# A change to a kernel

A Trainium2 kernel in raw Bass. Each change is traced through the code before it is run; then its result is given, and at the end why.

## The inputs

From the reference program:

~~~python
D_MODEL = 2048
BATCH = 1
SEQ = 256
DEPTH = 2
N_HEADS_MLA = 8
QK_NOPE_DIM = 128
QK_ROPE_DIM = 64
V_HEAD_DIM = 128
Q_LORA_RANK = 512
KV_LORA_RANK = 256
D_MLA = N_HEADS_MLA * V_HEAD_DIM
ROPE_THETA = 10000.0
Q_BLOCK = 128
POOL_WINDOWS = (2, 4, 8, 16)
N_POOL_GROUPS = 4
POOL_GROUP_DIM = 128
D_POOL = N_POOL_GROUPS * POOL_GROUP_DIM
N_CONV_HEADS = 4
CONV_HEAD_DIM = 128
D_CONV = N_CONV_HEADS * CONV_HEAD_DIM
CONV_WIDTH = 3
D_MIX = D_MLA + D_POOL + D_CONV
SPLIT_SIZES = (Q_LORA_RANK, KV_LORA_RANK, QK_ROPE_DIM, D_MLA, D_POOL, D_POOL, D_CONV, D_CONV, D_CONV, D_CONV)
D_IN_PROJ = sum(SPLIT_SIZES)
LN_EPS = 1e-5
RMS_EPS = 1e-6
DEEPNORM_ALPHA = (2 * DEPTH) ** 0.25
DEEPNORM_BETA = (8 * DEPTH) ** -0.25
DEPTH_2 = 1
HEAD_DIM = D_MODEL // 16
FOX_HEADS = 6
SWA_HEADS = 6
SWA_KV_HEADS = 2
MEM_HEADS = 4
MEM_LEN = 256
WINDOW = 128
D_FF = 5632
EPS = 1e-6
NEG_INF = -1e30
FOX_W = FOX_HEADS * HEAD_DIM
SWA_Q_W = SWA_HEADS * HEAD_DIM
MEM_W = MEM_HEADS * HEAD_DIM
def setup_inputs(seed=0):
    out = dict(first_inputs(seed))
    for name, value in second_inputs(seed + 1).items():
        if name != "x":
            out[name + "_2"] = value
    return out
def setup_inputs(seed=0):
    import zlib
    import numpy as np
    out = dict(_drawn_inputs(seed))
    spreads = {}
    factors = {'emb_ln_g': 4.604,
     'emb_ln_b': 4.037,
     'q_norm_g': 8.0,
     'kv_norm_g': 8.0,
     'pool_scale': 3.94,
     'b_out': 18.048,
     'ln_g': 3.582,
     'ln_b': 2.944,
     'ffn1_norm_2': 6.46,
     'mix_norm_2': 6.278,
     'mem_norm_2': 8.0,
     'fox_q_gain_2': 8.0,
     'fox_k_gain_2': 8.0,
     'swa_q_gain_2': 8.0,
     'swa_k_gain_2': 8.0,
     'swa_sinks_2': 31.352,
     'mem_q_gain_2': 8.0,
     'mem_k_gain_2': 8.0,
     'ffn2_norm_2': 7.394}
    for name, (base, spread) in spreads.items():
        noise = np.random.default_rng([zlib.crc32(name.encode()), seed]).standard_normal(out[name].shape)
        drawn = base * np.exp(spread * noise) if base else spread * noise
        out[name] = __import__('jax').numpy.asarray(drawn.astype(out[name].dtype))
    for name, factor in factors.items():
        out[name] = (out[name] * factor).astype(out[name].dtype)
    return out
~~~

## The kernel

This version passes the check below. Parts that the changes do not touch are left out, as marked.

~~~python
from contextlib import ExitStack
import numpy as np
import concourse.bass as bass
from concourse import mybir
F32 = mybir.dt.float32
F32R = mybir.dt.float32r
I32 = mybir.dt.int32
ALU = mybir.AluOpType
ACT = mybir.ActivationFunctionType
AX = mybir.AxisListType
P = 128
D = 2048
S = 256
KT = D // P
TB = S // P
DEPTH = 2
HEADS = 8
ROPE = 64
QLAT, KVLAT = 512, 256
KQ, KKV = QLAT // P, KVLAT // P
# ... lines 21 to 24 left out
FOX, SWA, SWA_KV, MEM = 6, 6, 2, 4
# ... lines 26 to 31 left out
QUAD = 32
# ... lines 33 to 39 stand in the diff
HEAD_SCALE = 128 ** -0.5
# ... lines 41 to 49 left out
def _column(name, width):
# ... lines 51 to 57 stand in the diff
        ("forget", FOX), ("sinks", SWA), ("inv_freq", 1), ("rope_sign", 1), ("count", max(WINDOWS)),
        ("fold", FOX), ("ident", P), ("ones", P), ("upto", TB * S), ("causal", TB * S), ("dist", TB * S)):
    _column(_name, _width)
NPAR = sum(w for _, w in COLUMNS)
class Region:
    def __init__(self, name, slabs, pieces, tiles, groups):
# ... lines 64 to 70 stand in the diff
            Region(f"uk{layer}", 1, (8, 8), 8, 8), Region(f"uv{layer}", 2, (4, 4), 2 * TB, 2),
# ... lines 72 to 78 stand in the diff
                        Region("nat1", 4, (8, 8), TB, 2), Region("mixout", KT, (8, 8), KT, 2)]
# ... lines 80 to 85 left out
    s = t = g = pairs = lows = units = ups = wides = 0
# ... lines 87 to 99 stand in the diff
                       if r.name.startswith(n)), "tile")
        r.layer = int(r.name[-1]) if r.name[-1].isdigit() else 0
        r.array = {"in_": "w_in", "lat": "w_lat", "uq": "w_uq", "uk": "w_uk", "uv": "w_uv", "pool": "w_pool", "out": "w_out",
                   "mem": "w_mem", "nat0": "w_first", "nat": "w_nat", "heads": "w_heads", "mixout": "w_mixout",
                   "up1": "w_up1", "up2": "w_up2", "wide1": "w_wide1", "wide2": "w_wide2", "down1": "w_down1",
                   "down2": "w_down2"}[
                       next(n for n in ("in_", "lat", "uq", "uk", "uv", "pool", "out", "mem", "nat0", "nat", "heads",
                                        "mixout", "up1", "up2", "wide1", "wide2", "down1", "down2") if r.name.startswith(n))]
        r.a0 = used.get(r.array, 0)
# ... lines 109 to 127 left out
REG = {r.name: r for r in REGIONS}
# ... lines 129 to 142 left out
RAW = 4
TURNED = 4
SPLIT = 2
# ... lines 146 to 149 left out
    at = r.g0 + (s - r.s0) * r.groups
# ... lines 151 to 158 left out
GAIN_OF = {"mix": ("mix_g", "wide11"), "ffn2": ("ffn2_g", "mixout")}
# ... lines 160 to 166 stand in the diff
LATE_VALUES = (1, 6)
# ... lines 168 to 177 left out
MIX_ORDER = [(2, 0, 1, 3)] * DEPTH + [(0, 1, 2, 3)]
def layer_steps(layer):
    steps = {}
    def put(slot, *step):
        for name, first in (("lat", 0), ("in_a", LATS), ("uq", 16), ("uk", 20), ("uv", 21), ("in_b", 23), ("in_c", 31),
                            ("pool", 33), ("in_d", 34), ("out", 48)):
            r = REG[f"{name}{layer}"]
            if first <= slot < first + r.n:
                steps.setdefault((r.name, slot - first), []).append(step)
    if layer == 0:
        put(9, "tables")
        put(15, "clear_key")
# ... lines 190 to 195 stand in the diff
    put(8, "lat_copy", layer, 1)
    for n, cut in enumerate(zip(LAT_MOVES, LAT_MOVES[1:])):
# ... lines 198 to 214 left out
    put(48 + 4, "shift", ln)
# ... lines 216 to 223 stand in the diff
    return steps
def mix_steps():
    steps = {}
    def put(slot, *step):
        where = (("nat0", slot) if slot < 8 else ("heads", slot - 8) if slot < 28 else ("nat1", slot - 28)
                 if slot < 32 else ("mixout", slot - 32))
        steps.setdefault(where, []).append(step)
# ... lines 231 to 258 left out
    def put(r, slot, *step):
        if slot >= r.n:
            r, slot = REGIONS[REGIONS.index(r) + 1], slot - r.n
        steps.setdefault((r.name, slot), []).append(step)
# ... lines 263 to 291 left out
def build(nc, t):
    with ExitStack() as ctx:
        cursor = [(nc.sbuf_base + 31) // 32 * 32]
        def at(name, shape, dt, offset=None):
# ... lines 296 to 300 left out
        raw = at("raw", [P, RAW, 16 * P], F32)
        high = at("high", [P, SPLIT, 16 * P], F32R)
        low = at("low", [P, SPLIT, 16 * P], F32R)
# ... lines 304 to 306 left out
        x_tok = at("x_tok", [P, TB, D], F32, x_at)
        memk = at("memk", [P, MEM, S], F32)
        rope_late = at("rope_late", [P, HEADS // 2, S], F32R, cursor[0] - 4 * S * MEM)
        memv = at("memv", [P, TB, MEM * P], F32)
# ... lines 311 to 324 left out
        lat = at("lat", [P, 8, S], F32, work)
# ... lines 326 to 342 left out
        memh = at("memh", [P, KT // 2, 2 * S], F32R, memh_at)
        mem_b = at("mem_b", [P, KT // 2, 2 * S], F32, memh_at)
# ... lines 345 to 347 left out
        up = at("up", [P, S], F32)
# ... lines 349 to 359 left out
        stage = at("stage", [P, TB, 2 * S], F32)
# ... lines 361 to 365 left out
        unit = at("unit", [P, 1], F32)
        cos = at("cos", [P, S], F32)
        sin = at("sin", [P, S], F32)
        par = at("par", [P, NPAR], F32)
# ... lines 370 to 388 left out
        sums = bank("sums", [P, 2 * S])
        def sem(name):
            return ctx.enter_context(nc.semaphore(name))
        loaded = [sem(f"loaded{i}") for i in range(RAW)]
# ... lines 393 to 396 left out
        products = sem("products")
# ... lines 398 to 406 stand in the diff
            sem(n) for n in ("mem_tok_in", "mem_h", "mem_l", "mem_var", "mem_root", "mem_scaled", "mem_normed", "mem_turned"))
# ... lines 408 to 416 left out
# ... lines 417 to 423 stand in the diff
# ... lines 424 to 434 left out
        scores_done, shifted, exps, probs, turns, turned_s, mixed, head_out = (
            sem(n) for n in ("scores_done", "shifted", "exps", "probs", "turns", "turned_s", "mixed", "head_out"))
# ... lines 437 to 440 left out
        first_half = sem("first_half")
# ... lines 442 to 446 left out
        def p_(name, i=0, n=1):
            o, w = AT[name]
            assert i + n <= w
            return par[:, o + i:o + i + n]
# ... lines 451 to 455 left out
        def walk(eng, slot, between, chain=None):
# ... lines 457 to 476 left out
        def val(base, per, i):
            return base if i is None else i.reg * (per * i.fours) + base
# ... lines 479 to 530 left out
        spare = (scale_a, scale_b, scale_c)
        affine = [affine_ab[:, n, :] for n in range(4)]
        def affine_to(ln, j, m):
            return x[:, tile_in_bank(ln, j, m), :] if ln == "ln1" else affine[j % 4][:, m * S:(m + 1) * S]
# ... lines 535 to 543 left out
# ... lines 544 to 550 stand in the diff
# ... lines 551 to 590 left out
        def bank_of(r, tile):
            if r.name[:3] == "mem" and tile >= TB:
                return (flat(turn_ps[:, :, :]), sums[:, :])[tile % TB]
            return acc_of(r, r.t0 + tile)
# ... lines 595 to 678 left out
# ... lines 679 to 698 stand in the diff
                if r.name[:4] == "in_b" and k == 1:
                    eng.wait_ge(stored, REG[f"uk{r.layer}"].t0)
                    for a in range(0, P, ROPE // 2):
                        b = a ^ (ROPE // 2)
                        eng.dma_start(rope_b[a:a + ROPE // 2, :, :], q[b:b + ROPE // 2, HEADS:, :]).then_inc(swapped, 16)
                if r.name == "in_a0" and k == 7:
                    eng.wait_ge(residual_done, 1)
# ... lines 706 to 713 stand in the diff
                    eng.dma_start(rows[:, :, :], t["rows"][r.layer, :, :, :]).then_inc(rows_in, 16)
                if r.name == "lat0" and k == 3:
                    eng.dma_start(pos[:, :], t["positions"]).then_inc(pos_in, 16)
# ... lines 717 to 727 left out
        def _(eng):
# ... lines 729 to 735 left out
            def product_natural(bank_, still, hi, lo, b, start, stop):
                xh, xl = still[:, b * P:(b + 1) * P], still[:, S + b * P:S + (b + 1) * P]
                eng.matmul(bank_, xh, hi, start=start, stop=False)
                eng.matmul(bank_, xl, hi, start=False, stop=False)
                return eng.matmul(bank_, xh, lo, start=False, stop=stop)
# ... lines 741 to 748 left out
            def slot(r, k, i):
# ... lines 750 to 758 left out
                pos_ = s % SPLIT
                def piece_ready(piece):
# ... lines 761 to 767 stand in the diff
                    elif four_banks(r):
                        eng.wait_ge(stored, max(r.t0 + tile - 3, REG[f"in_a{r.layer}"].t0 + 8 + (r.t0 + tile) % 2))
                        eng.wait_ge(lat_out, 2 * r.layer + 2)
                    elif r.name[:4] == "in_b" and tile < 2:
                        eng.wait_ge(stored, r.t0 + tile - 3)
                    elif r.name[:4] == "in_d" and tile == 0:
                        eng.wait_ge(stored, REG[f"in_c{r.layer}"].t0 + 1)
                    elif r.name == "nat0":
                        eng.wait_ge(wide_out, 2 * (r.wide0 - (tile < 2)))
                    elif r.name == "heads" and tile < 2:
                        eng.wait_ge(stored, r.t0 + tile - 3)
                    elif last_in(r, r.t0 + tile):
                        eng.wait_ge(shifted, TB * HEADS * (r.layer + 1))
                    elif r.name[:3] == "out" and tile < 2:
                        eng.wait_ge(stored, r.t0 - 1)
                    elif r.kind == "down" and tile < 2:
                        eng.wait_ge(wide_out, 2 * r.wide0 - 2)
                    elif r.name == "mixout" and tile < 2:
                        eng.wait_ge(shifted, TB * (MLA_ALL + FOX0 + FOX))
                    elif r.name == "mixout" and tile < 4:
                        eng.wait_ge(stored, r.t0)
                    elif r.t0 + tile >= 2:
                        eng.wait_ge(stored, val(r.t0 + tile - 1, per, i))
                    return bank_of(r, tile) if r.kind == "natural" else acc_of(r, r.t0 + tile)
# ... lines 792 to 796 left out
                if r.name in TOGETHER and k == 0:
                    banks = bank_free(0, 4), bank_free(1, 4)
                    order = [(b, n) for cut in ((0, 8), (8, 12), (12, KT)) for n in range(2) for b in range(*cut)]
                    for b, n in order:
# ... lines 801 to 810 left out
                        if n:
                            if b == KT - 1:
                                last.then_inc(products, 2)
                        elif b % 8 == 7:
# ... lines 815 to 820 stand in the diff
# ... lines 821 to 825 left out
                    per = pieces_of(r, k)[0] // 4
                    last_row = KT - 1 if r.up else CT - 1
                    for piece in range(2):
                        piece_ready(piece)
# ... lines 830 to 835 stand in the diff
                                w = slice(at_, at_ + 512)
# ... lines 837 to 908 left out
                elif r.kind == "uv":
                    piece_ready(0)
                    piece_ready(1)
                    for b in range(TB):
# ... lines 913 to 917 left out
                        last.then_inc(products, 1)
                else:
                    group, q_ = natural_at(r, k)
# ... lines 921 to 928 stand in the diff
                            a = bank_free(tile, 0) if q_ == 0 and piece == 0 else bank_of(r, tile)
                            for c in range(2 * piece, 2 * piece + 2):
                                w = slice(c * 512, (c + 1) * 512)
                                kt = 4 * q_ + c
# ... lines 933 to 940 stand in the diff
# ... lines 941 to 946 left out
            def latents(r, k):
                s, pos_ = r.s0 + k, (r.s0 + k) % SPLIT
                unit, name = int(k >= 4), split_norm(r.name)
# ... lines 950 to 956 stand in the diff
                    rows_ = range(first_row + per * piece, first_row + per * piece + per)
# ... lines 958 to 963 left out
                    if k == 0 and piece == 0:
                        for b in range(TB):
                            for row in rows_:
                                eng.wait_ge(split_h, split_count(name, row))
                                bank_, xh, xl, hi, lo = part(b, row)
# ... lines 969 to 975 stand in the diff
                            bank_, xh, xl, hi, lo = part(b, row)
# ... lines 977 to 982 left out
# ... lines 983 to 989 stand in the diff
                    eng.wait_ge(wide_out, 2 * (r.wide0 + u - 1))
                else:
                    eng.wait_ge(stored, val(r.t0 + 4 * (u - 1), 4, i))
# ... lines 993 to 1097 left out
            def turn_chunk(name, c):
                n = LAYER_NORMS.index(name)
                if name == "emb" and c == 0:
                    eng.wait_ge(par_in, 16)
                if name == "emb":
                    if c > 1:
                        eng.wait_ge(z_pool, TB * (c - 1))
                    else:
                        eng.wait_ge(z_done, TB + c)
                        if c:
                            eng.wait_ge(z_second, c)
                else:
                    eng.wait_ge(z_done, 5 * n - 2 + c + TB)
                    if c:
                        eng.wait_ge(z_second, 3 * n - 2 + c)
                for j in (2 * c, 2 * c + 1):
                    if j >= 4:
                        eng.wait_ge(split_l, split_count(name, 4 * (c - 2) + 3))
                    for m in range(2):
                        for b in range(TB):
                            kt = tile_in_bank(name, j, m)
                            last = eng.transpose(turn_banks[j % 4][:, m * S + b * P:m * S + (b + 1) * P],
# ... lines 1120 to 1142 stand in the diff
            def slot(r, k, i):
# ... lines 1144 to 1210 left out
            def natural_out(r, k, tile, prod_):
                if r.quiet:
                    return
                T, b = r.t0 + tile, tile % TB
                if r.kind == "natural" and b == 0:
                    eng.wait_ge(first_half, natural_groups(r, tile))
                else:
                    eng.wait_ge(products, prod_)
                wait_staged(eng, r, tile)
                scale = 1.0
# ... lines 1221 to 1229 stand in the diff
                eng.activation(dummy[:, :], ones[:, 0:1], ACT.Sqrt)
# ... lines 1231 to 1248 left out
            def layer_norm(name, fill):
                n, r = LAYER_NORMS.index(name), REG[AFTER_NORM[name]]
                if name == "emb":
# ... lines 1252 to 1266 stand in the diff
                    split_high(0, fill, 2, None)
# ... lines 1268 to 1287 stand in the diff
                        if name != "ln1" and j >= 4:
                            eng.wait_ge(split_l, split_count(name, 2 * (j - 4) + 1))
                        for m in range(2):
                            kt = tile_in_bank(name, j, m)
# ... lines 1292 to 1298 stand in the diff
                            if kt % 2:
# ... lines 1300 to 1305 left out
                    eng.activation(xs[:, 2 * j - 2:2 * j, 0:S], halves_of(affine[(j - 1) % 4]), ACT.Copy).then_inc(split_h, 2)
# ... lines 1307 to 1321 stand in the diff
                eng.activation(z[:, 1, w], token_major(name)[:, 1, w], ACT.Identity, bias=ln_bias[:, 1:2], scale=ln_inv[:, 1:2])\
# ... lines 1323 to 1330 left out
            def do(kind, *a):
# ... lines 1332 to 1350 left out
                                   mem_sq[:, 4 * b + c:4 * b + c + 1])
# ... lines 1352 to 1360 stand in the diff
# ... lines 1361 to 1493 left out
            def between(name):
                if mix_split(name) is not None:
                    n = mix_split(name)
                    for c in MIX_ORDER[n][2:]:
# ... lines 1498 to 1505 stand in the diff
# ... lines 1506 to 1534 left out
        def _(eng):
            chain = Chain(eng, dve_order)
            step_ = chain.step
            def split_low(piece, r, k, i):
                s = r.s0 + k
                n, at_ = widths_of(r, k)[piece], piece * widths_of(r, k)[0]
                w = slice(column_of(r, piece), column_of(r, piece) + n)
                eng.wait_ge((highs_a, highs_b)[piece], val(s + 1, 4, i))
                eng.tensor_tensor(low[:, s % SPLIT, w], raw[:, s % RAW, at_:at_ + n], high[:, s % SPLIT, w].bitcast(F32),
                                  ALU.subtract).then_inc((lows_a, lows_b)[piece], 1)
# ... lines 1545 to 1594 left out
            def store(r, k, i, tile, per):
# ... lines 1596 to 1608 left out
                def done(ins, and_wait=False):
                    ins.then_inc(stored, 1 + (r.spare if tile == r.tiles - 1 else 0))
                    if and_wait:
                        eng.wait_ge(stored, val(T + 1, per, i))
                if r.name[:3] == "out":
                    b, w = tile % TB, slice(512 * (tile // TB), 512 * (tile // TB + 1))
# ... lines 1615 to 1624 stand in the diff
                    wait_staged(eng, r, tile)
# ... lines 1626 to 1633 stand in the diff
                    xt = x[:, KT - TAIL_TILES + tile, :]
                    ins = eng.scalar_tensor_tensor(out=xt, in0=first, scalar=0.5, in1=xt, op0=ALU.mult, op1=ALU.add)
# ... lines 1636 to 1645 left out
                elif r.kind == "pool":
                    eng.wait_ge(gated, gates_done(r.layer, 8 + tile))
                    ins = eng.scalar_tensor_tensor(out=mix[:, 8 + tile, :], in0=pool_bank(r, tile),
# ... lines 1649 to 1651 left out
                elif r.name[:4] == "in_d" and tile % 4 == 0:
                    done(eng.tensor_tensor(branch[:, 2, :], first, second, ALU.add), True)
                    g = (tile + 3) // 4
                    ins = eng.tensor_tensor(mix[:, 12 + g, :], mix[:, 12 + g, :], branch[:, 2, :], ALU.mult)
# ... lines 1656 to 1670 left out
# ... lines 1671 to 1680 stand in the diff
                    eng.tensor_scalar(ln_offset, ln_total[:, 0:TB], -1.0 / D, None, ALU.mult)
# ... lines 1682 to 1963 left out
            def shifted_scores(n):
# ... lines 1965 to 1979 left out
                for b in range(TB):
# ... lines 1981 to 1989 left out
                    else:
                        ins = eng.scalar_tensor_tensor(out=to, in0=dist[:, b, 0:w], scalar=-slope, in1=from_,
# ... lines 1992 to 2013 left out
            def z_chunk(name, c):
                w = slice(512 * c, 512 * (c + 1))
# ... lines 2016 to 2023 stand in the diff
                    ins = eng.tensor_reduce(ln_sums[:, n:n + 1], x_tok[:, b, 512 * c:512 * (c + 1)], AX.X, ALU.add)
                    if c == 0:
                        step_(ins)
                        eng.tensor_scalar(ln_shift[:, b:b + 1], ln_sums[:, n:n + 1], -1.0 / 512, None, ALU.mult)\
                            .then_inc(x_first, 1)
                        eng.wait_ge(x_first, b + 1)
                step_(ins)
            def lows_of(name, j):
# ... lines 2032 to 2038 left out
                for m in range(2):
                    kt = tile_in_bank(name, j, m)
                    eng.tensor_scalar(affine_to(name, j, m), turn_banks[j % 4][:, m * S:(m + 1) * S], p_(g, o_ + kt),
# ... lines 2042 to 2048 stand in the diff
                    return
                for i in (j - 1, j):
                    eng.wait_ge(split_h, split_count(name, 2 * i + 1))
                    w = slice(2 * i, 2 * i + 2)
                    eng.tensor_tensor(xs[:, w, S:2 * S], halves_of(affine[i % 4]), xs[:, w, 0:S].bitcast(F32), ALU.subtract)\
# ... lines 2054 to 2064 stand in the diff
                    z_chunk(name, 1)
                    split_low(0, fill, 2, None)
                    split_low(1, fill, 2, None)
                    z_chunk(name, 2)
# ... lines 2069 to 2099 stand in the diff
                    step_(eng.tensor_scalar(neg_sink[:, :], p_("sinks", 0, SWA), -1.0, None, ALU.mult))
                    eng.wait_ge(wf_in, 16)
# ... lines 2102 to 2119 left out
        self.eng, self.sem, self.n, self.i, self.per = eng, sem, 0, None, 0
    def enter(self, i, r):
        self.i, self.per, self.start = i, 0, self.n
# ... lines 2123 to 2133 left out
def _rows(w, per, width):
    k, n = w.shape
    a = w.reshape(k // P // per, per, P, n // width, width).transpose(3, 0, 2, 1, 4)
    return np.ascontiguousarray(a).reshape(-1, P, per * width)
# ... lines 2138 to 2141 left out
def layout(inp):
# ... lines 2143 to 2147 left out
    half = ROPE // 2
# ... lines 2149 to 2161 left out
    per = P + ROPE
# ... lines 2163 to 2205 left out
    out["w_heads"] = heads[4:]
# ... lines 2207 to 2214 stand in the diff
    out["positions"] = np.ascontiguousarray(np.broadcast_to(a["positions"], (P, S)))
# ... lines 2216 to 2224 left out
        emb_g=_cols(a["emb_ln_g"]), emb_b=_cols(a["emb_ln_b"]), ffn1_g=_cols(a["ffn1_norm_2"]),
        mix_g=_cols(a["mix_norm_2"]), mem_g=_cols(a["mem_norm_2"]), ffn2_g=_cols(a["ffn2_norm_2"]),
# ... lines 2227 to 2248 left out
~~~

## The check

Each version is built for the chip and then run in the instruction-level simulator with its race detector on. The run must end, and the outputs must be finite and agree with the reference within bounds. A version can fail by a data race, a semaphore race, a deadlock, NaN or inf, wrong values, a read of memory that it has not written, or a refusal by the build. The simulator fills memory that was never written with NaN and refuses most reads of bytes that still belong to an earlier tile.

## Change 1, to the kernel above

~~~diff
--- before.py
+++ after.py
@@ -33,7 +33,6 @@
 WIDE = 6
 WIDE_TILES = 4
 TAIL_TILES = 4
-WARM = 4
 LN_EPS, RMS_EPS = 1e-5, 1e-6
 ALPHA = (2 * DEPTH) ** 0.25
 MLA_SCALE = (128 + ROPE) ** -0.5
@@ -51,7 +50,7 @@
     AT[name] = (sum(w for _, w in COLUMNS), width)
     COLUMNS.append((name, width))
 for _name, _width in (
-        ("emb_g", KT), ("emb_b", KT), ("ffn1_g", KT), ("mix_g", KT), ("mem_g", KT), ("ffn2_g", KT),
+        ("mem_g", KT), ("emb_g", KT), ("emb_b", KT), ("ffn1_g", KT), ("mix_g", KT), ("ffn2_g", KT),
         ("ln_g", DEPTH * KT), ("ln_b", DEPTH * KT), ("b_out", DEPTH * KT),
         ("q_g", DEPTH * KQ), ("kv_g", DEPTH * KKV), ("pool_s", DEPTH * GROUPS), ("conv", DEPTH * 3 * GROUPS),
         ("fox_q", 1), ("fox_k", 1), ("swa_q", 1), ("swa_k", 1), ("mem_q", 1), ("mem_k", 1),
@@ -64,7 +63,7 @@
         self.name, self.n, self.pieces, self.tiles, self.groups = name, slabs, pieces, tiles, groups
         self.blocks = sum(pieces)
 def plan():
-    regions = []
+    regions = [Region("mem0", 2, (8, 8), 0, 2)]
     for layer in range(DEPTH):
         regions += [
             Region(f"lat{layer}", 7, (8, 8), LATS, 2), Region(f"in_a{layer}", 9, (8, 8), 9, 2), Region(f"uq{layer}", 4, (4, 8), 12, 3),
@@ -72,7 +71,7 @@
             Region(f"in_b{layer}", 8, (8, 8), 8, 2),
             Region(f"in_c{layer}", 2, (8, 8), 2, 2), Region(f"pool{layer}", 1, (2, 2), 4, 4),
             Region(f"in_d{layer}", 13, (8, 8), 13, 2),
-            Region(f"out{layer}", KT, (8, 8), 4 * TB, 2), Region(f"mem{layer}", 4, (8, 8), 2 * TB, 2)]
+            Region(f"out{layer}", KT, (8, 8), 4 * TB, 2), Region(f"mem{layer + 1}", 3, (8, 8), 2 * TB, 2)]
     for part in (1, 2):
         if part == 2:
             regions += [Region("nat0", 8, (8, 8), 2 * TB, 2), Region("heads", 20, (8, 8), 5 * TB, 2),
@@ -87,13 +86,13 @@
     used = {}
     for r in regions:
         r.s0, r.t0, r.g0 = s, t, g
-        r.spare = int(r.name[:3] == "mem")
+        r.spare = int(r.name[:3] == "mem" and r.tiles > 0)
         s, t, g = s + r.n, t + r.tiles + r.spare, g + r.n * r.groups
         r.l0 = lows
         r.up, r.wide = r.name[:2] == "up", r.name[:4] == "wide"
-        r.quiet = r.name[:3] == "out" or r.name == "mem1" or r.name[:4] == "pool" or r.up or r.name[:3] == "lat"
+        r.quiet = r.name[:3] == "out" or r.name[:3] == "mem" or r.name[:4] == "pool" or r.up or r.name[:3] == "lat"
         lows += 0 if r.quiet else r.tiles
-        r.per = 2 if r.name[:3] == "mem" else 4
+        r.per = 4
         r.kind = next((k for n, k in (("up", "unit"), ("wide", "unit"), ("down", "down"), ("lat", "lat"), ("uq", "uq"), ("uk", "uk"), ("uv", "uv"),
                                       ("pool", "pool"), ("mem", "natural"), ("nat", "natural"), ("heads", "natural"),
                                       ("out", "natural"))
@@ -160,7 +159,11 @@
 def split_count(name, kt):
     return KT * SPLIT_NORMS.index(name) + kt + 1
 TOGETHER = ("mixout",)
-FILL = {"mem0": "ln0", "mem1": "ln1"}
+FILL = {"mem0": "emb", "mem1": "ln0", "mem2": "ln1"}
+MEM_CUTS = (0, 4, 10, KT)
+def memory_rows(e):
+    n = MEM_CUTS[e + 1] - MEM_CUTS[e]
+    return [(group, at) for group in range(2) for at in range(n)]
 AFTER_NORM = {"emb": "lat0", "ln0": "lat1", "ln1": "up10"}
 ACC_AT = {"emb": 0, "lat0": 4, "memory": 8, "ln0": 16, "lat1": 34, "ln1": 38, "memory_heads": 56}
 LAST_TURNS = {14: (0, 2), 15: (1, 1)}
@@ -190,6 +193,7 @@
         put(14, "memory_squares", 0)
         put(15, "memory_squares", 1)
         put(16, "memory_scale")
+        put(17, "memory_values")
     put(4, "lat_norm", layer, 0)
     put(5, "lat_copy", layer, 0)
     put(7, "lat_norm", layer, 1)
@@ -216,8 +220,8 @@
     put(48 + 5, "moments", ln, 0)
     put(48 + 8, "moments", ln, 1)
     put(48 + 12, "moments", ln, 2)
-    for n in range(4):
-        put(48 + 10 + n, "memory", 8 * layer + 2 * n, 8 * layer + 2 * n + 2)
+    for n in range(3):
+        put(48 + 10 + n, "memory", MEM_CUTS[layer + 1] + 2 * n, MEM_CUTS[layer + 1] + 2 * n + 2)
     put(3, "row", layer)
     for c in range(4):
         put(4 + c, "residual", layer, c)
@@ -398,9 +402,10 @@
         low_ready = sem("low_ready")
         stored = sem("stored")
         dve_order, act_order, pool_order = sem("dve_order"), sem("act_order"), sem("pool_order")
-        par_in, masks_in, pos_in, wf_in = (
-            sem(n) for n in ("par_in", "masks_in", "pos_in", "wf_in"))
-        mem_in = [sem(f"mem_in{n}") for n in range(DEPTH)]
+        gain_in, par_in, masks_in, pos_in, wf_in = (
+            sem(n) for n in ("gain_in", "par_in", "masks_in", "pos_in", "wf_in"))
+        mem_in = [sem(f"mem_in{n}") for n in range(DEPTH + 1)]
+        memory_half, memory_out, memory_valued = (sem(n) for n in ("memory_half", "memory_out", "memory_valued"))
         x_in = [sem(f"x_in{n}") for n in range(2 * TB)]
         x_first, x_sums = sem("x_first"), sem("x_sums")
         mem_tok_in, mem_h, mem_l, mem_var, mem_root, mem_scaled, mem_normed, mem_turned = (
@@ -417,7 +422,7 @@
         split_l = sem("split_l")
         embedded = sem("embedded")
         unit_there, ln_scaled, z_second, z_pool = (sem(n) for n in ("unit_there", "ln_scaled", "z_second", "z_pool"))
-        first_in = [sem(f"first_in{n}") for n in range(4)]
+        first_in = [sem(f"first_in{n}") for n in range(2 * RAW)]
         angles, tables = sem("angles"), sem("tables")
         silu_done, hidden_done = sem("silu_done"), sem("hidden_done")
         unit_half, unit_turned, unit_high = sem("unit_half"), sem("unit_turned"), sem("unit_high")
@@ -544,7 +549,9 @@
         mem_total, mem_eps = mem_stat[:, 16:18], mem_stat[:, 18:20]
         mem_variance, mem_rooted, mem_inv = (mem_stat[:, 20 + 10 * n:30 + 10 * n] for n in range(3))
         def memory_tile(n):
-            return mem_b[:, n % 8, S:2 * S], memh[:, n % 8, :], p_("mem_g", n), mem_in[n // 8]
+            e = sum(n >= cut for cut in MEM_CUTS[1:])
+            at_ = n - MEM_CUTS[e]
+            return mem_b[:, at_, S:2 * S], memh[:, at_, :], p_("mem_g", n), mem_in[e]
         def in_mix(r):
             return memh if r.name[:3] == "mem" else mixs if r.name[:3] == "out" or r.name == "mixout" else xs
         def wait_added(eng, r, kt):
@@ -679,20 +686,26 @@
         @block.sync
         def _(eng):
             cut = AT["upto"][0]
+            def in_halves(s, r, k):
+                for n in range(2):
+                    w = slice(8 * P * n, 8 * P * (n + 1))
+                    eng.dma_start(raw[:, s, w], t[r.array][r.a0 + k, :, w]).then_inc(first_in[2 * s + n], 16)
+            eng.dma_start(par[:, 0:KT], t["par"][:, 0:KT]).then_inc(gain_in, 16)
+            eng.dma_start(mem_b[:, 0:MEM_CUTS[1], S:2 * S], t["mem"][:, 0:MEM_CUTS[1], :]).then_inc(mem_in[0], 16)
+            in_halves(0, REG["mem0"], 0)
             for n in range(2 * TB):
                 b, w = n // 2, slice(n % 2 * D // 2, (n % 2 + 1) * D // 2)
                 eng.dma_start(x_tok[:, b, w], t["x"][:, b, w]).then_inc(x_in[n], 16)
-            eng.dma_start(par[:, 0:cut], t["par"][:, 0:cut]).then_inc(par_in, 16)
+            eng.dma_start(par[:, KT:cut], t["par"][:, KT:cut]).then_inc(par_in, 16)
+            in_halves(1, REG["mem0"], 1)
             def slot(r, k, i):
                 s = r.s0 + k
                 if i is not None or s >= RAW:
                     eng.wait_ge(lows_a, val(s - RAW + 1, 4, i))
                     eng.wait_ge(lows_b, val(s - RAW + 1, 4, i))
-                if i is None and s < 2:
-                    for m in range(2) if s == 0 else []:
-                        for n in range(2):
-                            w = slice(8 * P * n, 8 * P * (n + 1))
-                            eng.dma_start(raw[:, m, w], t[r.array][m, :, w]).then_inc(first_in[2 * m + n], 16)
+                if i is None and s < RAW:
+                    if s >= 2:
+                        in_halves(s, r, k)
                 else:
                     w = slice(0, sum(widths_of(r, k)))
                     eng.dma_start(raw[:, s % RAW, w], t[r.array][val(r.a0 + k, 4, i), :, w]).then_inc(loaded[s % RAW], 16)
@@ -706,8 +719,8 @@
                     eng.dma_start(mem_tok[:, :, :], t["mem_tok"]).then_inc(mem_tok_in, 16)
                 if r.name[:3] == "out" and k == 8:
                     eng.wait_ge(stored, r.t0 + TB)
-                    eng.dma_start(mem_b[:, :, S:2 * S], t["mem"][:, 8 * r.layer:8 * r.layer + 8, :])\
-                        .then_inc(mem_in[r.layer], 16)
+                    lo, hi = MEM_CUTS[r.layer + 1:r.layer + 3]
+                    eng.dma_start(mem_b[:, 0:hi - lo, S:2 * S], t["mem"][:, lo:hi, :]).then_inc(mem_in[r.layer + 1], 16)
                 if r.kind == "lat" and k == 5:
                     if r.layer:
                         eng.wait_ge(products, r.g0)
@@ -761,7 +774,8 @@
                     eng.wait_ge((lows_a, lows_b)[piece], val(s + 1, 4, i))
                 def bank_free(tile, per):
                     if r.name[:3] == "mem" and tile >= TB:
-                        eng.wait_ge(turned_s, HEADS * (r.layer + 1))
+                        if r.layer:
+                            eng.wait_ge(turned_s, HEADS * r.layer)
                     elif r.name[:4] == "in_a" and tile < 2:
                         eng.wait_ge(lat_out, 2 * r.layer + 1)
                         eng.wait_ge(stored, r.t0)
@@ -815,6 +829,25 @@
                             last.then_inc(products, 1)
                 elif r.kind == "lat":
                     latents(r, k)
+                elif r.name[:3] == "mem":
+                    rows_ = memory_rows(r.layer)
+                    for piece in range(2):
+                        half = 2 * k + piece
+                        first_turn = 3 if r.layer else 2
+                        if half >= first_turn:
+                            turn_chunk(FILL[r.name], half - first_turn)
+                        piece_ready(piece)
+                        for b in range(TB):
+                            for c, (group, at_) in enumerate(rows_[2 * half:2 * half + 2]):
+                                tile, end = TB * group + b, at_ == len(rows_) // 2 - 1
+                                a = bank_free(tile, 0) if at_ == 0 else bank_of(r, tile)
+                                w = slice((2 * piece + c) * 512, (2 * piece + c + 1) * 512)
+                                if b == 0:
+                                    eng.wait_ge(mem_l, MEM_CUTS[r.layer] + at_ + 1)
+                                last = product_natural(a, memh[:, at_, :], high[:, pos_, w], low[:, pos_, w], b, at_ == 0, end)
+                            if b == 0 and end:
+                                last.then_inc(first_half if r.layer else memory_half, 1)
+                        last.then_inc(products, 1)
                 elif r.kind == "unit":
                     u, q_ = divmod(k, r.span)
                     if q_ == 0:
@@ -830,6 +863,8 @@
                         for b in range(TB):
                             for c in range(per):
                                 row = 4 * q_ + per * piece + c
+                                if r.name == "up10" and b == 0 and row == 4 and u == 0 and i is None:
+                                    turn_chunk("ln1", 3)
                                 if b == 0 and u == 0 and i is None and split_norm(r.name):
                                     wait_split(eng, split_norm(r.name), row)
                                 at_ = column_of(r, piece) + 512 * c
@@ -921,8 +956,6 @@
                     for piece in range(2):
                         for step in halfway if piece else []:
                             do(*step)
-                        if r.name in FILL and 3 <= 2 * k + piece < 7:
-                            turn_chunk(FILL[r.name], 2 * k + piece - 3)
                         piece_ready(piece)
                         for b in range(TB):
                             tile = TB * group + b
@@ -933,8 +966,6 @@
                                 at_ = kt
                                 if b == 0 and r.name == "nat0":
                                     wait_split(eng, "mix", kt)
-                                if b == 0 and r.name[:3] == "mem":
-                                    eng.wait_ge(mem_l, 8 * r.layer + kt + 1)
                                 if r.name[:3] == "out":
                                     at_ = 4 * MIX_ORDER[r.layer][q_] + c
                                     if k < 4 and b == 0 and c == 0:
@@ -950,7 +981,9 @@
                 width = (QLAT, KEYS)[unit]
                 first_row, per = lat_rows(k)
                 if k == 0 and r.layer:
-                    eng.wait_ge(stored, REG["mem0"].t0 + TB)
+                    eng.wait_ge(stored, REG["mem1"].t0 + TB)
+                elif k == 0:
+                    eng.wait_ge(memory_out, TB)
                 if k == 4:
                     wait_split(eng, name, KT - 1)
                 for piece in range(2):
@@ -969,7 +1002,7 @@
                                 eng.matmul(bank_, xh, hi, start=row == 0, stop=False)
                     for b in range(TB):
                         for row in rows_:
-                            if name == "emb" and unit == 0 and b == 0 and row in (2, 4):
+                            if unit == 0 and b == 0 and row in ((2, 4) if name == "emb" else (4,)):
                                 turn_chunk(name, row // 2 + 1)
                             if unit == 0 and b == 0:
                                 wait_split(eng, name, row)
@@ -983,7 +1016,7 @@
                     last.then_inc(products, 1)
             def unit_bank_free(r, u, i):
                 if r.name == "up10" and i is None and u == 0:
-                    eng.wait_ge(stored, REG["mem1"].t0 + TB)
+                    eng.wait_ge(stored, REG["mem2"].t0 + TB)
                 elif r.up and i is None and u == 0 and r.name[-1] == "1":
                     eng.wait_ge(wide_out, 2 * r.wide0 - 2)
                 elif r.wide and u >= 2:
@@ -1120,23 +1153,17 @@
                                                  z[:, b, kt * P:(kt + 1) * P], ident)
                     last.then_inc(turned_x, 1)
             def between(name):
-                if name == "lat0":
-                    eng.wait_ge(x_in[0], 16)
-                    eng.wait_ge(x_in[1], 16)
-                    for n in range(WARM):
-                        eng.matmul(sums[:, :], x_tok[:, 0, 0:P], x_tok[:, 0, 0:2 * S], start=True, stop=True)
-                    turn_chunk("emb", 0)
-                    turn_chunk("emb", 1)
+                pass
             walk(eng, slot, between)
         @block.scalar
         def _(eng):
             def split_high(piece, r, k, i):
                 s = r.s0 + k
                 n, at_ = widths_of(r, k)[piece], piece * widths_of(r, k)[0]
-                if i is None and s < 2:
+                if i is None and s < RAW:
                     eng.wait_ge(first_in[2 * s + piece], 16)
                 else:
-                    eng.wait_ge(loaded[s % RAW], val(16 * (s // RAW + (s % RAW >= 2)), 16, i))
+                    eng.wait_ge(loaded[s % RAW], val(16 * (s // RAW), 16, i))
                 wait_slot_free(eng, r, k, i, piece)
                 to = column_of(r, piece)
                 eng.activation(high[:, s % SPLIT, to:to + n], raw[:, s % RAW, at_:at_ + n], ACT.Copy).then_inc((highs_a, highs_b)[piece], 1)
@@ -1221,9 +1248,6 @@
                 if r.name[:3] == "nat" or r.name == "heads":
                     eng.wait_ge(token_scale, 1)
                     scale = token[:, 2, b:b + 1]
-                elif r.name == "mem0" and tile < TB:
-                    eng.wait_ge(mem_scaled, 1)
-                    scale = mem_inv[:, 8 + b:9 + b]
                 eng.activation(natural_dest(r, tile)[:, 0:S], bank_of(r, tile)[:, 0:S], ACT.Copy, scale=scale)\
                     .then_inc(low_ready, 1)
             def take_root(name):
@@ -1252,15 +1276,19 @@
                     eng.wait_ge(unit_there, 1)
                 eng.activation(dummy[:, :], unit[:, :], ACT.Sqrt)
                 if name == "emb":
+                    eng.wait_ge(gain_in, 16)
+                    do("memory", 0, MEM_CUTS[1])
+                    split_high(0, fill, 0, None)
+                    split_high(1, fill, 0, None)
                     whole_squares()
+                    split_high(0, fill, 1, None)
                 else:
                     moments(name, 3)
                     split_high(1, fill, 1, None)
                 eng.wait_ge(variance, N_OF[name] + 1)
                 eng.activation(ln_root, ln_var, ACT.Sqrt).then_inc(root, 1)
                 if name == "emb":
-                    split_high(0, r, 0, None)
-                    split_high(1, r, 0, None)
+                    split_high(1, fill, 1, None)
                     second_scaled(name, 1)
                     eng.wait_ge(par_in, 16)
                 else:
@@ -1268,20 +1296,18 @@
                     split_high(1, fill, 2, None)
                     for c in range(1, 4):
                         second_scaled(name, c)
-                    split_high(0, fill, 3, None)
                 o_ = KT if name == "ln1" else 0
                 g, b = ("emb_g", "emb_b") if name == "emb" else ("ln_g", "ln_b")
                 for j in range(KT // 2):
                     if name == "emb":
-                        for piece, k in {2: [(0, 1)], 4: [(1, 1)], 6: [(0, 2)]}.get(j, []):
+                        if j == 1:
+                            memory_copies(fill, 0)
+                        if j == 4:
+                            memory_copies(fill, 1)
+                        for piece, k in {2: [(0, 0), (1, 0)], 4: [(0, 1)], 5: [(1, 1)], 6: [(0, 2)]}.get(j, []):
                             split_high(piece, r, k, None)
-                    elif j == 1:
-                        for tile in range(TB):
-                            natural_out(fill, 1, tile, fill.g0 + 2 * fill.per)
-                    elif j == 2:
-                        split_high(1, fill, 3, None)
-                    elif j == 4:
-                        split_high(0, r, 0, None)
+                    elif j in (2, 4):
+                        split_high(j // 4, r, 0, None)
                     from_ = [turn_banks[j % 4][:, m * S:(m + 1) * S] for m in range(2)]
                     if j % 2 == 0:
                         eng.wait_ge(turned_x, KT // 2 * n + j + 1)
@@ -1292,7 +1318,7 @@
                             eng.activation(affine_to(name, j, m), from_[m], ACT.Identity, bias=p_(b, o_ + kt),
                                            scale=p_(g, o_ + kt)).then_inc(embedded, 1)
                         if j == 6 and name != "emb":
-                            split_high(1, r, 0, None)
+                            split_high(0, r, 1, None)
                         continue
                     if name == "ln1":
                         for kt in range(2 * j - 2, 2 * j + 2):
@@ -1307,15 +1333,19 @@
                     eng.wait_ge(embedded_v, KT // 2 * n + j + 1)
                     eng.activation(xs[:, 2 * j:2 * j + 2, 0:S], halves_of(affine[j % 4]), ACT.Copy).then_inc(split_h, 2)
                 if name != "emb":
-                    split_high(0, r, 1, None)
-                    for tile in range(TB, 2 * TB):
-                        natural_out(fill, 3, tile, fill.g0 + 4 * fill.per)
                     split_high(1, r, 1, None)
                 if name == "ln1":
                     for q4 in range(4):
                         eng.wait_ge(embedded, KT // 2 * n + 2 * q4 + 2)
                         eng.wait_ge(embedded_v, KT // 2 * n + 2 * q4 + 2)
                         eng.activation(square[:, 4 * q4:4 * q4 + 4, :], x[:, 4 * q4:4 * q4 + 4, :], ACT.Square).then_inc(squared, 1)
+            def memory_copies(fill, group):
+                for b in range(TB):
+                    if b == 0:
+                        eng.wait_ge(memory_half, group + 1)
+                    else:
+                        eng.wait_ge(products, fill.g0 + 2 * group + 2)
+                    eng.activation((memv, stage)[group][:, b, :], bank_of(fill, TB * group + b), ACT.Copy).then_inc(memory_out, 1)
             def second_scaled(name, c):
                 eng.wait_ge(ln_scaled, LAYER_NORMS.index(name) + 1)
                 w = slice(512 * c, 512 * (c + 1))
@@ -1352,9 +1382,13 @@
                 elif kind == "memory_scale":
                     eng.wait_ge(mem_var, 1)
                     eng.activation(mem_rooted[:, 8:10], mem_variance[:, 8:10], ACT.Sqrt).then_inc(mem_root, 1)
+                elif kind == "memory_values":
+                    eng.wait_ge(mem_scaled, 1)
+                    for b in range(TB):
+                        eng.activation(memv[:, b, :], memv[:, b, :], ACT.Copy, scale=mem_inv[:, 8 + b:9 + b]).then_inc(memory_valued, 1)
                 elif kind == "memory_heads":
                     b = a[0]
-                    eng.wait_ge(stored, REG["mem1"].t0 + 2 * TB)
+                    eng.wait_ge(stored, REG["mem2"].t0 + 2 * TB)
                     for n in range(MEM):
                         accumulate(accumulations("memory_heads", 4 * b + n), ACT.Square, stage[:, b, n * P:(n + 1) * P],
                                    mem_sq[:, 8 + 4 * b + n:9 + 4 * b + n])
@@ -1498,8 +1532,6 @@
                         do("mix_split", n, c)
                 for n in norms_before(name):
                     do("gain", n, KT - 1)
-                if name == "lat0":
-                    layer_norm("emb", None)
             walk(eng, slot, between)
         @block.gpsimd
         def _(eng):
@@ -1615,10 +1647,12 @@
                     done(eng.tensor_tensor(z[:, b, w], acc[T % 2][:, :], x_tok[:, b, w], ALU.add))
                 elif r.kind in ("natural", "uv"):
                     b = tile % TB
-                    if r.name == "mem1" and tile >= TB:
+                    if r.name[:3] == "mem" and tile >= TB:
+                        eng.wait_ge(memory_out, 2 * TB)
                         done(eng.tensor_tensor(stage[:, b, :], bank_of(r, tile), stage[:, b, :], ALU.add))
                         return
-                    if r.name == "mem1":
+                    if r.name[:3] == "mem":
+                        eng.wait_ge(memory_valued, TB)
                         done(eng.scalar_tensor_tensor(out=memv[:, b, :], in0=acc[T % 2][:, :], scalar=mem_inv[:, 8 + b:9 + b],
                                                       in1=memv[:, b, :], op0=ALU.mult, op1=ALU.add))
                         return
@@ -1626,8 +1660,6 @@
                     to, from_ = natural_dest(r, tile)[:, S:2 * S], bank_of(r, tile)[:, S:2 * S]
                     if r.name[:3] == "nat" or r.name == "heads":
                         done(eng.tensor_scalar(to, from_, token[:, 2, b:b + 1], None, ALU.mult))
-                    elif r.name == "mem0" and tile < TB:
-                        done(eng.tensor_scalar(to, from_, mem_inv[:, 8 + b:9 + b], None, ALU.mult))
                     else:
                         done(eng.tensor_copy(to, from_))
                 elif r.kind == "down":
@@ -1671,10 +1703,10 @@
             def add_squares(name, run, tmp, xt, last):
                 step_(eng.tensor_tensor(tmp, xt, xt, ALU.mult))
                 added(name, eng.tensor_tensor(run[:, S:2 * S], run[:, S:2 * S], tmp, ALU.add), last)
-            def variance_of(name):
+            def variance_of(name, fill=None):
                 c = N_OF[name]
                 if name == "emb":
-                    whole_sums()
+                    whole_sums(fill)
                     eng.tensor_reduce(ln_total[:, 0:TB], ln_sums[:, 0:8].rearrange("p (n c) -> p n c", c=4), AX.X,
                                       ALU.add).then_inc(x_sums, 1)
                     eng.wait_ge(x_sums, 1)
@@ -2016,8 +2048,10 @@
                 for b in range(1 if c else TB):
                     eng.tensor_scalar(z[:, b, w], token_major(name)[:, b, w], ln_offset[:, b:b + 1], ln_inv[:, b:b + 1],
                                       ALU.add, ALU.mult).then_inc(z_done, 1)
-            def whole_sums():
+            def whole_sums(fill):
                 for n in range(4 * TB):
+                    if n == 1:
+                        split_low(1, fill, 0, None)
                     b, c = n // 4, n % 4
                     if c % 2 == 0:
                         eng.wait_ge(x_in[n // 2], 16)
@@ -2042,7 +2076,7 @@
                                       p_(b, o_ + kt), ALU.mult, ALU.add).then_inc(embedded_v, 1)
                 eng.wait_ge(embedded_v, KT // 2 * n + j + 1)
                 if j == 7 and name != "emb":
-                    split_low(1, REG[AFTER_NORM[name]], 0, None)
+                    split_low(0, REG[AFTER_NORM[name]], 1, None)
                 if name == "ln1":
                     for kt in range(2 * j - 2, 2 * j + 2):
                         split_low_of(name, kt, "ffn1_g")
@@ -2054,11 +2088,15 @@
                         .then_inc(split_l, 2)
             def layer_norm(name, fill):
                 r = REG[AFTER_NORM[name]]
-                variance_of(name)
+                if name == "emb":
+                    do("memory", 0, MEM_CUTS[1])
+                    split_low(0, fill, 0, None)
+                variance_of(name, fill)
                 z_chunk(name, 0)
                 if name == "emb":
-                    split_low(0, r, 0, None)
+                    split_low(0, fill, 1, None)
                     z_chunk(name, 1)
+                    split_low(1, fill, 1, None)
                     eng.wait_ge(par_in, 16)
                 else:
                     split_low(1, fill, 1, None)
@@ -2069,31 +2107,27 @@
                     z_chunk(name, 3)
                 for j in range(KT // 2):
                     if name == "emb":
-                        for piece, k in {2: [(1, 0)], 4: [(0, 1), (1, 1)], 6: [(0, 2)]}.get(j, []):
+                        for piece, k in {2: [(0, 0), (1, 0)], 4: [(0, 1), (1, 1)], 6: [(0, 2)]}.get(j, []):
                             split_low(piece, r, k, None)
                     elif j == 2:
                         for tile in range(TB):
                             store(fill, 1, None, tile, 0)
-                        split_low(0, fill, 3, None)
+                        split_low(0, r, 0, None)
                     elif j == 4:
-                        split_low(1, fill, 3, None)
-                    elif j == 6:
-                        split_low(0, r, 0, None)
+                        split_low(1, r, 0, None)
                     lows_of(name, j)
                 if name != "emb":
-                    split_low(0, r, 1, None)
+                    split_low(1, r, 1, None)
                     for tile in range(TB, 2 * TB):
-                        store(fill, 3, None, tile, 0)
-                    split_low(1, r, 1, None)
+                        store(fill, 2, None, tile, 0)
                 if name == "ln1":
                     eng.wait_ge(squared, 1)
                     for q4 in range(1, 4):
                         eng.wait_ge(squared, q4 + 1)
                         step_(eng.tensor_tensor(square[:, 0:4, :], square[:, 0:4, :], square[:, 4 * q4:4 * q4 + 4, :], ALU.add))
             def between(name):
-                if name == "lat0":
+                if name == "mem0":
                     eng.memset(unit[:, :], 1.0).then_inc(unit_there, 1)
-                    layer_norm("emb", None)
                 if name == "in_b0":
                     for g in ("fox_q", "swa_q", "mem_q"):
                         step_(eng.tensor_scalar(p_(g), p_(g), HEAD_SCALE, None, ALU.mult))
@@ -2207,8 +2241,9 @@
     out["wf"] = np.ascontiguousarray(w[:, fl].reshape(KT, P, FOX).transpose(1, 0, 2)).reshape(P, KT * FOX)
     order = list(range(FOX + SWA, FOX + SWA + MEM)) + [FOX + (2 + h) % SWA for h in range(SWA)] + list(range(FOX))
     out["w_mixout"] = _tiles(a["w_out_2"][0].reshape(KT, P, D)[order].reshape(D, D))
-    mk, mv = (_rows(a[f"w_mem_{n}_2"][0], 4, 512).reshape(DEPTH, 2, P, D) for n in "kv")
-    out["w_mem"] = np.ascontiguousarray(np.stack([mv, mk], 1)).reshape(8, P, D)
+    parts = [a[f"w_mem_{n}_2"][0].reshape(KT, P, 512) for n in "vk"]
+    blocks = [parts[group][MEM_CUTS[e] + at] for e in range(len(MEM_CUTS) - 1) for group, at in memory_rows(e)]
+    out["w_mem"] = np.ascontiguousarray(np.stack(blocks).reshape(8, 4, P, 512).transpose(0, 2, 1, 3)).reshape(8, P, D)
     out["mem"] = np.ascontiguousarray(a["mem_2"][0].T.reshape(KT, P, S).transpose(1, 0, 2))
     out["mem_tok"] = np.ascontiguousarray(a["mem_2"][0].reshape(TB, P, D).transpose(1, 0, 2))
     out["x"] = np.ascontiguousarray(a["x"][0].reshape(TB, P, D).transpose(1, 0, 2))
~~~

### Trace

1. The diff, in order.
   - `WARM` goes. `mem_g` becomes the first `par` column.
   - Regions: a new `mem0` (2 slabs, 0 tiles) opens the run. `mem1` and `mem2` have 3 slabs each.
   - `spare`, `quiet`, `per`, `FILL`, `MEM_CUTS` and `memory_rows` change.
   - Steps: `memory_values` at slot 17, and three `memory` steps per layer.
   - Semaphores: `gain_in`, a third `mem_in`, `memory_half`, `memory_out`, `memory_valued`, and eight `first_in`.
   - Sync queue: `in_halves`, split `par` loads, cut `mem` loads.
   - TensorE: a `mem` branch holding `turn_chunk`, `memory_out` and `stored` waits, and `turn_chunk` chunk 3 moved into `latents` (row 4) and into the `up10` unit loop (row 4).
   - ScalarE: `first_in`/`loaded` counts, moved `split_high` calls, `memory_copies`, `memory_values`.
   - VectorE: moved `split_low` calls, and stores that accumulate into `memv` and `stage`.
   - Layout: `w_mem` reordered.

2. Weights against rows. `MEM_CUTS` is (0,4,10,16), so `memory_rows` gives 8, 12 and 12 blocks, or 32 = 8 slabs of 4. `mem0` has a0 = 0, `mem1` 2, `mem2` 5. Half 0 of `mem0` takes `rows_[0:2]` = (0,0),(0,1), and half 3 takes (1,2),(1,3). The layout stacks the same order with "vk", so group 0 is the values. The indices agree.

3. Loads. `raw` slots 0 to 3 use `first_in[2*s+n]`, with slots 0 and 1 issued up front and 2 and 3 by `if s >= 2: in_halves(s, r, k)`. From s = 4, ScalarE waits for `16 * (s // RAW)` = 16, the first increment of `loaded[0]`. Counts match.

4. Is `mem_g` there for the first `memory` step? `gain_in` covers `par[:, 0:KT]`, and ScalarE waits for it before `do("memory", 0, MEM_CUTS[1])`. VectorE's own wait lines are left out. The later cuts are 4..10 and 10..16, matching the DMA's `lo, hi`, and at most 6 of the 8 `mem_b` rows are used.

5. Products and copies of `mem0`. Each piece increments `products` once, four in all, equal to groups × slabs. `memory_copies` group 0 waits for `memory_half` 1 (b = 0) and `products` 2 (b = 1); group 1 waits for 2 and 4. These are exactly the last matmuls of each bank. `lat0` then waits for `memory_out` 2 before reusing the group 0 banks.

6. Does `memory_values` read `memv` on ScalarE without a wait on its own writer? `lat0` on TensorE waits for `memory_out` 2, and later ScalarE work waits on the products that follow. The write is therefore ordered before slot 17. The store waits for `memory_valued` 2, and the `stage` store for `memory_out` 4.

7. Now the transposes of a norm. For `mem1` and `mem2`, `first_turn = 3` and `half` runs 0..5, so `turn_chunk(FILL[r.name], half - first_turn)` issues chunks 0, 1 and 2 at halves 3, 4 and 5. Each chunk does j = 2c and 2c+1 and increments `turned_x` once per j, so six increments per norm come from the `mem` region. The removed line had issued `3 <= 2 * k + piece < 7`, chunks 0 to 3, inside the four-slab region.

8. Chunk 3 (j = 6, 7) for `ln1` now sits in the unit branch: `if r.name == "up10" and b == 0 and row == 4 and u == 0 and i is None`. The row is `4 * q_ + per * piece + c`. Row 4 comes with q_ = 1, piece 0, c = 0, so k = 1. The loop header there reads `for piece in range(2):` and then `piece_ready(piece)`, before `for b` and `for c`. Before chunk 3, TensorE thus waits for `lows_a` ≥ s+1 with s = `up10`.s0 + 1.

9. Who supplies that count? On VectorE it is `split_low(0, REG[AFTER_NORM[name]], 1, None)`, under `if j == 7 and name != "emb"`, after the j = 7 affine has read `turn_banks[3]`. `split_low` itself waits for `highs_a` of the same s. On ScalarE, `split_high(0, r, 1, None)` is under `if j == 6 and name != "emb"`, inside the `j % 2 == 0` path. That path has already executed `eng.wait_ge(turned_x, KT // 2 * n + j + 1)`, that is 8n + 7.

10. Could `turned_x` reach 8n + 7 by another route? Earlier norms give 8 each, so the base is 8n. Chunks 0 to 2 give 8n + 6, and the seventh comes only from chunk 3. Could some other call split `up10` k = 1 piece 0 sooner? The ScalarE calls on `r` are (0,0) at j = 2, (1,0) at j = 4, (0,1) at j = 6 and (1,1) at the end. ScalarE is strict FIFO by the Trainium skill's TensorE page, so nothing later in its stream runs past the j = 6 wait.

11. The cycle: TensorE holds at `piece_ready(0)` of slab 1 until `lows_a` rises. VectorE needs `highs_a` from ScalarE. ScalarE holds at `turned_x` ≥ 8n + 7. That increment is behind TensorE's own wait. It depends on no timing.

12. `ln0` has the same shape in `latents`: row 4 belongs to k = 1 piece 0 (`unit == 0`, 512 columns, four rows a slab), and the same `split_high(0, r, 1)` follows the j = 6 wait. Where `latents` waits for `lows_a` of its slab is left out, so whether the hang is already there stays open. `emb` escapes: its (0,1) split is at j = 4 on both engines, ahead of chunk 3.

13. Remaining places. The old code took `split_high(1, r, 0)` at j = 6, when chunk 3 was already issued in the `mem` region, so the cycle is new. The `stored` totals are unchanged, since `mem0` adds no tiles and no spare.

14. Weighing: the memory bookkeeping closes wherever printed. The cycle of steps 8 to 11 stands on printed lines and is met on every schedule, at `up10` at the latest and perhaps at `lat1`. The forecast is that the run stops with TensorE, ScalarE and VectorE waiting on one another.

Verdict before the run: it deadlocks (chance of passing: 5 in 100).

### Result

The version deadlocked.

~~~text
DeadlockException: Deadlock detected!
simulate(): machine quiescent with 5 timeline(s) still parked — deadlock:
  Core 0: DVE waits for PE, PE waits for DVE.
  The program has branches, so an instruction said to be still to come may never run.
  Core 0: DVE is stuck at I-17778 (EventSemaphore, just before kernel.py:2075): turned_x (Sem144) is 14 and must be >= 16. PE I-3960 (Matmult, kernel.py:1152) would add 1, but comes 5 instructions after I-3955, where PE is stuck; 9 more instructions would add to it.
  Core 0: PE is stuck at I-3955 (EventSemaphore, just before kernel.py:1152): lows_a (Sem106) is 69 and must be >= 70. DVE I-17783 (TensorTensor, kernel.py:1575) would add 1, but comes 4 instructions after I-17778, where DVE is stuck; 290 more instructions would add to it.
  Core 0: PL is stuck at I-21367 (EventSemaphore, just after kernel.py:1565): barrier_Pool_Activation_PE_DVE_SP_gather (Sem96) is 0 and must be >= 4. SP I-21364 (Drain, just after kernel.py:737) would add 1, but comes 666 instructions after I-362, where SP is stuck; 3 more instructions would add to it.
  Core 0: SP is stuck at I-362 (EventSemaphore, just before kernel.py:711): lows_a (Sem106) is 69 and must be >= 70. DVE I-17783 (TensorTensor, kernel.py:1575) would add 1, but comes 4 instructions after I-17778, where DVE is stuck; 290 more instructions would add to it.
  ... the rest is left out
~~~

## Trying a fix

Step 12 names this cycle at `lat1`: its `s0` is 68, so PE needs `lows_a` 70 for slab 1, while DVE at j = 7 needs `turned_x` 16 and has 14. With the splits left where they are, chunk 3 must precede that slab's wait, and likewise at `up10`, by steps 8 to 11.

~~~diff
--- before.py
+++ after.py
@@ -859,4 +859,6 @@
                     per = pieces_of(r, k)[0] // 4
                     last_row = KT - 1 if r.up else CT - 1
+                    if r.name == "up10" and k == 1 and i is None:
+                        turn_chunk("ln1", 3)
                     for piece in range(2):
                         piece_ready(piece)
@@ -864,6 +866,4 @@
                             for c in range(per):
                                 row = 4 * q_ + per * piece + c
-                                if r.name == "up10" and b == 0 and row == 4 and u == 0 and i is None:
-                                    turn_chunk("ln1", 3)
                                 if b == 0 and u == 0 and i is None and split_norm(r.name):
                                     wait_split(eng, split_norm(r.name), row)
@@ -985,4 +985,6 @@
                 elif k == 0:
                     eng.wait_ge(memory_out, TB)
+                if k == 1 and r.layer:
+                    turn_chunk(name, 3)
                 if k == 4:
                     wait_split(eng, name, KT - 1)
@@ -1003,5 +1005,5 @@
                     for b in range(TB):
                         for row in rows_:
-                            if unit == 0 and b == 0 and row in ((2, 4) if name == "emb" else (4,)):
+                            if name == "emb" and unit == 0 and b == 0 and row in (2, 4):
                                 turn_chunk(name, row // 2 + 1)
                             if unit == 0 and b == 0:
~~~

Chunk 3 now waits only for the z chunks and for `split_l` through kt 7, which VectorE supplies at j = 3, before it needs the `turned_x` of chunk 3. Slab 0's second piece is split at j = 4, before those waits. The order among TensorE's matmuls and transposes and the number of increments stay the same. The remaining risk is a fault in later, unreached memory stores or in left-out lines, so a pass is likely but not certain. Chance of passing: 80 in 100.

The patched version passed the check.

The pass confirms that the run ends with correct values; the patched version was not run on a chip. The patch cures the fault: chunk 3 moves ahead of the slab wait, its place among TensorE's printed matmuls is unchanged, and no wait is added. No printed overlap or part of the change is given up. Neither hunk was tested alone, so the need for the one at `up10` rests on the code. `emb` needs no mending.

## Why change 1 failed

The deciding rule comes from code and message: in-order queues stop for good when each waits for an increment queued behind the other's wait. Before the change, chunk 3 was issued in the fourth slab of the `mem` region, ahead of every slab wait of the next region. A chip would hang too, since the debugging page of the Trainium skill names unsatisfiable semaphore waits as a cause of hangs.

The trace in hindsight. Steps 8 to 11 decided it, and they hold. The walk was made at `up10`, while the run stopped first at `lat1`, in `ln0`. Step 12 had named that place and left it open, because the wait of `latents` for `lows_a` is left out; the message settles that doubt. The same cycle at `up10` was not reached in the failing version, and the patched version moves chunk 3 at both places. Step 6 leans partly on product waits that are not printed. That ScalarE was parked at its own j = 6 wait is likely, not shown.

To carry over. When transposes move from one region into the next region's slab loop, check that the high and low splits that slab waits for are issued, on both engines, before those engines wait for the same transposes; otherwise issue the transposes before the slab's wait.
